# A change to a kernel

A Trainium2 kernel in raw Bass. Each change is traced through the code before it is run; then its result is given, and at the end why.

## The inputs

From the reference program:

~~~python
D_MODEL = 1024
BATCH = 1
SEQ = 256
DEPTH = 2
POOL_WINDOWS = (2, 4, 8, 16)
POOL_WIDTH = 512
POOL_GROUP = POOL_WIDTH // len(POOL_WINDOWS)
N_HEADS = 8
HEAD_DIM = 64
ATTN_WIDTH = N_HEADS * HEAD_DIM
MOBA_BLOCK = 256
MOBA_TOP_K = 3
Q_CHUNK = 64
ROPE_THETA = 10000.0
N_BRANCH = 2
IN_WIDTH = POOL_WIDTH + 3 * ATTN_WIDTH + N_BRANCH * D_MODEL
D_FF = 2816
EPS = 1e-6
NEG = -1e30
GDN_HEADS = 4
GDN_DK = 128
GDN_DV = 128
GDN_CONV = 4
GDN_CHUNK = 64
RET_HEADS = 4
RET_DK = 64
RET_DV = 128
RET_CHUNK = 64
DIL_HEADS = 4
DIL_DH = 128
DIL_PATTERNS = ((128, 1), (512, 4), (2048, 16))
DIFF_HEADS = 4
DIFF_DK = 64
DIFF_DV = 128
Q_BLOCK = 128
GDN_QK_W = GDN_HEADS * GDN_DK
GDN_V_W = GDN_HEADS * GDN_DV
GDN_CONV_W = 2 * GDN_QK_W + GDN_V_W
RET_QK_W = RET_HEADS * RET_DK
RET_V_W = RET_HEADS * RET_DV
IN0_SPLITS = (GDN_CONV_W, GDN_V_W, GDN_HEADS, GDN_HEADS, RET_QK_W, RET_QK_W, RET_V_W, RET_V_W)
IN0_W = sum(IN0_SPLITS)
MIX0_W = GDN_V_W + RET_V_W
def setup_inputs(seed=0):
    out = dict(first_inputs(seed))
    for name, value in second_inputs(seed + 1).items():
        if name != "x":
            out[name + "_2"] = value
    return out
def setup_inputs(seed=0):
    import zlib
    import numpy as np
    out = dict(_drawn_inputs(seed))
    spreads = {}
    factors = {'q_norm': 3.072,
     'k_norm': 2.902,
     'l0_ffn1_norm_2': 6.898,
     'l0_mix_norm_2': 3.474,
     'l0_gdn_norm_2': 8.0,
     'l0_ffn2_norm_2': 8.0,
     'l1_ffn1_norm_2': 8.0,
     'l1_mix_norm_2': 15.443,
     'l1_lambda_q1_2': 3.592,
     'l1_lambda_k1_2': 7.087,
     'l1_lambda_k2_2': 8.0,
     'l1_diff_norm_2': 200.0,
     'l1_ffn2_norm_2': 31.612,
     'final_norm_2': 24.286}
    for name, (base, spread) in spreads.items():
        noise = np.random.default_rng([zlib.crc32(name.encode()), seed]).standard_normal(out[name].shape)
        drawn = base * np.exp(spread * noise) if base else spread * noise
        out[name] = jnp.asarray(drawn.astype(out[name].dtype))
    for name, factor in factors.items():
        out[name] = (out[name] * factor).astype(out[name].dtype)
    return out
~~~

## The kernel

This version passes the check below. Parts that the changes do not touch are left out, as marked.

~~~python
from contextlib import ExitStack
import math
from concourse import mybir
F32 = mybir.dt.float32
F32R = mybir.dt.float32r
ALU = mybir.AluOpType
ACT = mybir.ActivationFunctionType
AX_X = mybir.AxisListType.X
P = 128
SEQ = 256
TT = SEQ // P
D = 1024
# ... lines 13 to 46 left out
def build(nc, program, t):
# ... lines 48 to 60 left out
    with ExitStack() as ctx:
        def sb(name, shape, dt=F32):
# ... lines 63 to 65 left out
        bank = [ctx.enter_context(nc.psum_tensor(f"bank{i}", [P, 512], F32)) for i in range(8)]
# ... lines 67 to 72 left out
        ident, gain = ident_gain[:, 0:P], ident_gain[:, P:]
# ... lines 74 to 140 left out
        y_done = sem("pool_product_done")
# ... lines 142 to 160 left out
        M = {name: sem("delta_" + name) for name in (
            "ba_hi", "ba_split", "ba_t_done", "ba_t_copied", "ba_done", "abs_ready", "exps_ready", "softplus_ready", "g_ready", "ug_ready", "sums_done",
            "gcum_copied", "e4_ready", "rstd_diag", "rstd_row_done", "rstd_row_ready", "diff_done", "diff_ready", "decay_ready", "row_exp",
            "ct_scaled", "ct_ready", "conv_ready", "co_ready", "q_squared", "ssq_done", "a_ready", "co_turned", "kd_ready", "kc_ready", "vb_ready",
# ... lines 165 to 171 stand in the diff
        diff_normed = sem("diff_normed")
        mean_ready = sem("mean_square_ready")
        rstd_ready = sem("rstd_ready")
        half_ready = sem("minus_half_ready")
# ... lines 176 to 204 left out
        def retention_probs(h):
            buf = G["pr"] if h < 2 else G["decay_oa"]
            return buf[:, (h % 2) * 384:(h % 2) * 384 + 384]
        def psum3(b, k):
            return bank[b][:, :].rearrange("p (k q) -> p k q", k=k)
        A = carve(dict(probs=768, probs_t=768, u=1024, q=1024, k=1024, v=1024, sq=1024, rot=1024, qt=1024,
                       kt=1024, gates=4096, pool_w=512, pool_scale=4, qk_norm=128, pool_mean=1536,
                       mask=384, rope=256, rope_g=512, qa=1024, minus_one=2))
        B = carve(dict(probs=768, probs_t=768, cq=1024, ck=1024, cv=1024, dq=1024, dk=1024, dv=1024, rot=1024, rot_q=1024,
                       cqt=1024, ckt=1024, qa=1024, dkt=1024, diff=1024, sq=1024, prod=256,
# ... lines 215 to 228 stand in the diff
        qk_m = mats(xn[:, 1, :])
        state = gate[:, :, :].rearrange("p t c -> p (t c)").rearrange("p (h e) -> p h e", h=4)
        v_new = hid[:, :, :].rearrange("p t c -> p (t c)").rearrange("p (h e) -> p h e", h=4)
        A_PARAMS = ("pool_w", "pool_scale", "qk_norm", "pool_mean", "mask", "rope")
# ... lines 233 to 238 left out
        def _(sp):
            def load_x(j):
                tt, cols = j // 2, slice((j % 2) * 512, (j % 2 + 1) * 512)
# ... lines 242 to 260 left out
            for i, j in enumerate((0, 1, 3)):
                tt, cols = j // 2, slice((j % 2) * 512, (j % 2 + 1) * 512)
# ... lines 263 to 266 left out
        def _(pool):
# ... lines 268 to 284 left out
            def rotate_cq(k):
# ... lines 286 to 288 left out
                b = lambda v: v.unsqueeze(2).broadcast_to([P, TT, 4, v.shape[2]])
# ... lines 290 to 295 left out
            def norm_map(g, i, n):
                pool.wait_ge(exp_done, g + 1)
                pr = A["probs"][:, (g % 2) * 384:(g % 2) * 384 + 384]
                nc.gpsimd.tensor_tensor(expsum[:, 1, :, i], expsum[:, 0, :, i], A["minus_one"], ALU.pow).then_inc(sum_inverted, 1)
                pool.wait_ge(sum_inverted, n + 1)
                for tt, cols in enumerate((slice(0, P), slice(P, 3 * P))):
                    ins = nc.gpsimd.tensor_scalar(pr[:, cols], pr[:, cols], expsum[:, 1, tt, i:i + 1], None, ALU.mult)
                ins.then_inc(map_normed, 1)
            def load_dil_diff():
                for name in B_PARAMS:
                    src = t["b_" + name]
                    pool.dma_start(B[name], src.to_broadcast([P, src.shape[1]]) if src.shape[0] == 1 else src).then_inc(params_in, 16)
            def load_delta_ret():
# ... lines 309 to 314 stand in the diff
                h0 = head_norm0[k]
                per_head = lambda v: v.rearrange("p (n w) -> p n w", w=P)
                head_rstd(h0, 8)
                head_rstd(h0 + 1, 8)
                pool.wait_ge(act_evac, evac0[k] + 8)
                gz = per_head(G["gz"])
                nc.gpsimd.tensor_tensor(gz, gz, G["gdn_norm"].unsqueeze(1).broadcast_to([P, 8, P]), ALU.mult).then_inc(M["gz_ready"], 1)
# ... lines 322 to 360 left out
        def _(act):
            def split_hi(m, s, first_in_slot=False):
                if m == 0:
                    for q in range(1, 4):
                        part = slice(q * 512, (q + 1) * 512)
                        act.wait_ge(first_landed[q], 16)
                        nc.scalar.activation(w_hi[0][:, part], w_raw[0][:, part], ACT.Copy).then_inc(
# ... lines 368 to 389 left out
            def xt_high(turn, norm=None, halves=range(4)):
                for j in halves:
# ... lines 392 to 396 left out
                    if norm is None:
                        nc.scalar.activation(xt_hi[:, 4 * g:4 * g + 4, toks], psum3(4 + j, 4), ACT.Copy).then_inc(xt_hi_done, 1)
# ... lines 399 to 482 left out
            def exp_map(g, i):
                act.wait_ge(max_ready, g + 1)
                pr = A["probs"][:, (g % 2) * 384:(g % 2) * 384 + 384]
# ... lines 486 to 494 left out
            def pair_high(src, dst):
                nc.scalar.activation(dst[0], psum3(src, 2), ACT.Copy).then_inc(bt_hi_done, 1)
# ... lines 497 to 502 left out
            def pool_attn(k, i):
                n0, e0, g0 = first_piece[k], evac0[k], map0[k]
                u, q, kk, v = (tok(A[name]) for name in ("u", "q", "k", "v"))
                for p in range(PIECES["pool_attn"]):
# ... lines 507 to 517 left out
                    if p == 5:
# ... lines 519 to 523 left out
                        act.wait_ge(y_done, i + 1)
# ... lines 525 to 551 left out
            def delta_ret(k):
# ... lines 553 to 581 left out
                def square_output(tt):
                    act.wait_ge(M["o_done"], tt + 1)
# ... lines 584 to 590 left out
                for p in range(PIECES["delta_ret"]):
# ... lines 592 to 609 left out
                    if p == 4:
                        take_tokens(0, 2, tok(G["rqk_ob"]), ACT.Copy)
                        act.wait_ge(M["diff_ready"], 1)
                        nc.scalar.activation(G["decay_oa"], G["decay_oa"], ACT.Exp).then_inc(M["decay_ready"], 1)
# ... lines 614 to 641 left out
                    if p == 12:
# ... lines 643 to 648 left out
                        act.wait_ge(M["ds_done"], 1)
                        nc.scalar.activation(state.rearrange("p h e -> p (h e)"), bank[5][:, :], ACT.Copy).then_inc(M["s_ready"], 1)
# ... lines 651 to 771 left out
        def _(dve):
            steps = [0]
            def link(ins):
                steps[0] += 1
                ins.then_inc(dve_step, 1)
                dve.wait_ge(dve_step, steps[0])
            def split_lo(m, s):
                if isinstance(m, int) and m == 0:
                    for q in range(1, 4):
                        part = slice(q * 512, (q + 1) * 512)
                        dve.wait_ge(hi_done if q == 3 else first_hi, 1 if q == 3 else q)
                        nc.vector.tensor_tensor(w_lo[0][:, part], w_raw[0][:, part], w_hi[0][:, part].bitcast(F32),
                                                ALU.subtract).then_inc(lo_done if q == 3 else first_lo, 1)
                    return
                if isinstance(m, int) and m == 1:
                    for h in range(2):
                        part = slice(h * 1024, (h + 1) * 1024)
                        dve.wait_ge(hi_done if h else second_hi, 2 if h else 1)
                        nc.vector.tensor_tensor(w_lo[1][:, part], w_raw[1][:, part], w_hi[1][:, part].bitcast(F32),
                                                ALU.subtract).then_inc(lo_done if h else second_lo, 1)
                    return
                dve.wait_ge(hi_done, m + 1)
                nc.vector.tensor_tensor(w_lo[s][:, :], w_raw[s][:, :], w_hi[s][:, :].bitcast(F32),
                                        ALU.subtract).then_inc(lo_done, 1)
# ... lines 796 to 802 left out
            def split_opening():
                dve.wait_ge(first_landed[0], 16)
                link(nc.vector.tensor_copy(w_hi[0][:, 0:512], w_raw[0][:, 0:512]))
                nc.vector.tensor_tensor(w_lo[0][:, 0:512], w_raw[0][:, 0:512], w_hi[0][:, 0:512].bitcast(F32),
                                        ALU.subtract).then_inc(first_lo, 1)
            def xt_low(turn, norm=None, halves=range(4)):
                for j in halves:
# ... lines 810 to 814 left out
                    if norm is None:
                        nc.vector.tensor_tensor(xt_lo[:, 4 * g:4 * g + 4, toks], psum3(4 + j, 4),
                                                xt_hi[:, 4 * g:4 * g + 4, toks].bitcast(F32), ALU.subtract).then_inc(xt_lo_done, 1)
# ... lines 818 to 829 left out
            def ffn(f, k):
# ... lines 831 to 848 left out
                def ht_low(c):
                    dve.wait_ge(ht_hi_done, c + (NCH * f + 1))
                    nc.vector.tensor_tensor(hidden_parts(c)[1], hid_t.rearrange("p (k q) -> p k q", k=2),
                                            hidden_parts(c)[0].bitcast(F32), ALU.subtract).then_inc(ht_lo_done, 1)
# ... lines 853 to 954 left out
            def delta_ret(k):
# ... lines 956 to 958 left out
                th = lambda v: v.unsqueeze(2).broadcast_to([P, 8, P])
                flat = lambda v: v.rearrange("p t h q -> p (t h) q")
                each = lambda v: v.unsqueeze(1).broadcast_to([P, 8, P])
                beta, e4, gc, scal = gates[:, 56:64], G["e4"], G["gc"], G["scal"]
                conv = G["conv"]
                tab = G["rope"].rearrange("p (c t d) -> p c t d", c=2, t=TT)
                ret = G["ret"].rearrange("p (h q) -> p h q", h=4)
                decay = per_head(G["decay_oa"])
                def scale_channels(i):
                    dve.wait_ge(used, n0 + CONV_PIECES[i] + 2)
                    b0 = 2 if i == 2 else 0
                    row = rstd_row.unsqueeze(1).broadcast_to([P, 2, SEQ])
                    for b in range(2):
                        ins = nc.vector.tensor_tensor(ct[i % 2][:, 2 * b:2 * b + 2, 3:259], psum3(b0 + b, 2), row, ALU.mult)
                    ins.then_inc(M["ct_scaled"], 1)
                def convolve(i, taps=(0, 1, 2)):
                    for j in taps:
# ... lines 976 to 982 left out
                        if j < 2:
                            link(ins)
                        else:
                            ins.then_inc(M["conv_ready"], 1)
                def key_scalars():
                    dve.wait_ge(M["ssq_done"], 1)
                    dve.wait_ge(M["e4_ready"], 1)
                    link(nc.vector.tensor_scalar(hstat[:, 0, 0:8], bank[6][:, 0:8], EPS, None, ALU.add))
                    nc.vector.reciprocal(hstat[:, 1, 0:8], hstat[:, 0, 0:8]).then_inc(hmean_ready, 1)
                    dve.wait_ge(hmean_ready, h0 + 1)
                    link(nc.vector.tensor_tensor(scal[:, 0:8], beta, hstat[:, 1, 0:8], ALU.mult))
# ... lines 994 to 996 left out
                    dve.wait_ge(M["rs_done"], 1)
                    nc.vector.tensor_scalar(scal[:, 16:24], bank[0][:, 400:408], EPS, P * EPS, ALU.add, ALU.mult)
                def mask_by_token(out, b0):
                    for n in range(8):
# ... lines 1001 to 1020 stand in the diff
                    nc.vector.scalar_tensor_tensor(out=pr[:, 0:SEQ], in0=bank[h % 2][:, 0:SEQ], scalar=0.125,
                                                   in1=ret[:, h, :], op0=ALU.mult, op1=ALU.mult)
                    nc.vector.scalar_tensor_tensor(out=pr[:, SEQ:384], in0=bank[h % 2][:, SEQ:384], scalar=0.125,
                                                   in1=ret[:, h, 0:P], op0=ALU.mult, op1=ALU.mult).then_inc(M["rs_ready"], 1)
                def second_side():
                    dve.wait_ge(M["vw_done"], 1)
                    for h in range(4):
                        ins = nc.vector.scalar_tensor_tensor(out=mats(G["u"])[:, 1, h, :], in0=psum3(4, 4)[:, h, :], scalar=e4[:, 4 + h:5 + h],
                                                             in1=mats(G["vb"])[:, 1, h, :], op0=ALU.mult, op1=ALU.add)
                    ins.then_inc(M["rhs_ready"], 1)
                def output_mean(tt):
                    dve.wait_ge(hsq_done, h0 + 3 + tt)
                    cols = slice(4 * tt, 4 * tt + 4)
                    nc.vector.scalar_tensor_tensor(out=hstat[:, 1, cols], in0=hstat[:, 0, cols], scalar=1.0 / P,
                                                   in1=scal[:, 16 + 4 * tt:20 + 4 * tt], op0=ALU.mult, op1=ALU.add).then_inc(hmean_ready, 1)
                def norm_output(tt):
                    dve.wait_ge(hrstd_ready, h0 + 3 + tt)
                    if tt == 0:
                        dve.wait_ge(M["gz_ready"], 1)
                    for h in range(4):
                        at = slice((4 * tt + h) * P, (4 * tt + h + 1) * P)
                        ins = nc.vector.scalar_tensor_tensor(out=G["decay_oa"][:, at], in0=psum3(6 + tt, 4)[:, h, :],
# ... lines 1043 to 1046 left out
                nc.vector.tensor_tensor(ba_parts[:, :, 8:16], G["ba"].rearrange("p (k c) -> p k c", k=KT), ba_parts[:, :, 0:8].bitcast(F32), ALU.subtract).then_inc(M["ba_split"], 1)
                dve.wait_ge(rstd_ready, TT * (k + 1))
                for tt in range(TT):
                    ins = nc.vector.tensor_scalar(rstd_diag[:, tt * P:(tt + 1) * P], ident[:, :], stat[:, 2, tt:tt + 1], None, ALU.mult)
                ins.then_inc(M["rstd_diag"], 1)
                last = PIECES["delta_ret"] - 1
                for p in range(PIECES["delta_ret"]):
# ... lines 1054 to 1063 left out
                        siblings(4)
                        convolve(2, (2,))
                    if p == 11:
                        siblings(5)
                        decay_scores(2)
# ... lines 1069 to 1074 stand in the diff
                    if p == 1:
                        dve.wait_ge(M["ba_t_done"], 1)
                        nc.vector.tensor_copy(G["rt"][0:16, SEQ:2 * SEQ], bank[4][0:16, 0:SEQ]).then_inc(M["ba_t_copied"], 1)
                        dve.wait_ge(M["ba_done"], 1)
                        parts = bank[5][:, 256:288].rearrange("p (t c) -> p t c", t=TT)
                        ba = G["ba"][:, 0:16].rearrange("p (t c) -> p t c", t=TT)
                        link(nc.vector.tensor_copy(ba, parts[:, :, 0:8]))
                        link(nc.vector.tensor_tensor(ba, ba, parts[:, :, 8:16], ALU.add))
                        g2 = lambda a: gates[:, a:a + 8].rearrange("p (t h) -> p t h", t=TT)
                        dt = G["alog_dt"][:, 4:8]
                        nc.vector.tensor_tensor(g2(40), ba[:, :, 0:4], stat[:, 2, :].unsqueeze(2).broadcast_to([P, TT, 4]), ALU.mult)
# ... lines 1086 to 1088 left out
                        link(ins)
                        link(nc.vector.tensor_scalar(gates[:, 8:16], gates[:, 0:8], -1.0, None, ALU.mult))
# ... lines 1091 to 1094 left out
                        link(nc.vector.scalar_tensor_tensor(out=gates[:, 8:16], in0=gates[:, 0:8], scalar=0.0,
                                                            in1=gates[:, 24:32], op0=ALU.max, op1=ALU.add))
                        ea = gates[:, 32:36].unsqueeze(1).broadcast_to([P, TT, 4])
                        link(nc.vector.scalar_tensor_tensor(out=g2(0), in0=g2(8), scalar=-1.0, in1=ea, op0=ALU.mult, op1=ALU.mult))
                        link(nc.vector.tensor_scalar(gates[:, 48:56], gates[:, 48:56], 1.0, None, ALU.add))
                        nc.vector.reciprocal(beta, gates[:, 48:56]).then_inc(M["g_ready"], 1)
                        nc.vector.tensor_tensor(per_head(G["decay_oa"]), G["before"].unsqueeze(1).broadcast_to([P, 8, P]),
# ... lines 1102 to 1106 left out
                    if p == 3:
                        dve.wait_ge(M["diff_done"], 1)
                        dve.wait_ge(M["gcum_copied"], 1)
                        for i in range(8):
                            ins = nc.vector.scalar_tensor_tensor(out=decay[:, i, :], in0=psum3(6 + i // 4, 4)[:, i % 4, :],
                                                                 scalar=gc[:, i:i + 1], in1=G["below"], op0=ALU.subtract, op1=ALU.add)
                        ins.then_inc(M["diff_ready"], 1)
                        convolve(0)
                    if p == 4:
                        dve.wait_ge(act_evac, e0 + 2)
                        rope(heads(G["rqk_ob"]), heads(G["rg"]), tab[:, 0], tab[:, 1], 64).then_inc(qk_ready, 1)
                    if p == 5:
# ... lines 1119 to 1122 left out
                        mask_by_token(at_m, 4).then_inc(M["at_ready"], 1)
                    if p == 6:
                        for tt in range(TT):
                            dve.wait_ge(M["at_turned"], tt + 1)
# ... lines 1127 to 1135 stand in the diff
                        dve.wait_ge(M["qk_done"], 1)
                        mask_by_token(qk_m, 2).then_inc(M["qk_masked"], 1)
                        dve.wait_ge(M["row_exp"], 1)
                        qd = G["qdt"].rearrange("p (h q) -> p h q", h=4)
# ... lines 1140 to 1152 left out
                    if p == 13:
# ... lines 1154 to 1156 left out
                        nc.vector.tensor_tensor(G["rqk_ob"], G["rqk_ob"], G["rg"], ALU.mult).then_inc(M["half_normed"], 1)
# ... lines 1158 to 1170 left out
            def dil_diff(k):
                n0, e0, g0, rp = first_piece[k], evac0[k], map0[k], rope0[k]
                tab = B["rope"].rearrange("p (c t d) -> p c t d", c=2, t=TT)
# ... lines 1174 to 1177 left out
                def rotate(name, j, tables, w):
                    dve.wait_ge(act_evac, e0 + 2 * j + 2)
                    rope(heads(B[name], w), heads(B["rot"], w), tables[:, 0], tables[:, 1], w).then_inc(qk_ready, 1)
                def take_pair(h):
                    dve.wait_ge(pv_done, g0 + 2 * h + 2)
                    i = 2 * h
                    link(nc.vector.reciprocal(expsum[:, 1, :, i:i + 2], expsum[:, 0, :, i:i + 2]))
                    second = expsum[:, 1, :, i + 1]
                    link(nc.vector.tensor_scalar(second, second, lam[:, 5:6], None, ALU.mult))
                    for tt in range(TT):
                        prod = B["prod"][:, tt * P:(tt + 1) * P]
                        link(nc.vector.tensor_scalar(prod, bank[7][:, tt * 256 + P:tt * 256 + 256],
# ... lines 1190 to 1193 left out
                def lambda_sums():
                    pairs = B["lambdas"].rearrange("p (m w d) -> p m w d", m=2, w=2)
                    prods = B["prod"][:, 0:128].rearrange("p (m d) -> p m d", m=2)
                    link(nc.vector.tensor_tensor(prods, pairs[:, :, 0], pairs[:, :, 1], ALU.mult))
                    nc.vector.tensor_reduce(lam[:, 0:2], prods, AX_X, ALU.add).then_inc(lam_sums, 1)
                    link(nc.vector.tensor_scalar(B["diff_norm"], B["diff_norm"], 1.0 - LAMBDA_INIT, None, ALU.mult))
# ... lines 1200 to 1282 left out
            def rope(x, rot, cos, sin, w):
# ... lines 1284 to 1289 left out
            def soft(g, scale, mask):
                pr = A["probs"][:, (g % 2) * 384:(g % 2) * 384 + 384]
# ... lines 1292 to 1298 left out
                nc.vector.tensor_reduce(negmax[:, g % 2, 1:2], pr[:, P:3 * P], AX_X, ALU.max, negate=True).then_inc(max_ready, 1)
# ... lines 1300 to 1306 left out
            def pair_low(c, src, dst):
                dve.wait_ge(bt_hi_done, c + 1)
                nc.vector.tensor_tensor(dst[1], psum3(src, 2), dst[0].bitcast(F32), ALU.subtract).then_inc(bt_lo_done, 1)
# ... lines 1310 to 1320 left out
            def pool_attn(k, i):
                n0, g0, c0, o0 = first_piece[k], map0[k], head_norm0[k], out0[k]
                rg = A["rope_g"].rearrange("p (w c t d) -> p w c t d", w=2, c=2, t=TT)
# ... lines 1324 to 1326 left out
                def rotate(which, name):
                    head_scale(c0 + which, 16, 64, A[name].rearrange("p (n w) -> p n w", w=64))
                    rope(heads(A[name]), heads(A["rot"]), rg[:, which, 0], rg[:, which, 1], 64).then_inc(qk_ready, 1)
# ... lines 1330 to 1416 left out
        def _(pe):
# ... lines 1418 to 1627 left out
            def values_of_pair(g, bank_half, v0, v1):
                pe.wait_ge(pt_ready, g + 2)
                for tt, (k0, lo) in enumerate(((0, 0), (SEQ, P))):
                    for odd in range(2):
                        out = bank[7][64 * odd:64 * odd + 64, bank_half * SEQ + lo:(bank_half + 1) * SEQ]
                        turned = A["probs_t"][:, odd * 384 + k0:odd * 384 + k0 + SEQ - lo]
                        ins = nc.tensor.matmul(out, (v0, v1)[tt][:, 64 * odd:64 * odd + 64], turned, start=tt == 0, stop=tt == 1,
                                               skip_group_check=True)
                        if tt:
                            ins.then_inc(pv_done, 1)
            def pool_attn(k, i):
# ... lines 1639 to 1666 left out
                for p in range(16):
# ... lines 1668 to 1684 left out
                    if p == 5:
# ... lines 1686 to 1689 left out
                        ins.then_inc(y_done, 1)
# ... lines 1691 to 1720 left out
            def delta_ret(k):
                n0, e0 = first_piece[k], evac0[k]
                rt = G["rt"].rearrange("p (c q) -> p c q", c=4)
                qdt, kd, kc = (G[name].rearrange("p (h q) -> p h q", h=4) for name in ("qdt", "kd", "kc"))
                vb, uu, rv = mats(G["vb"]), mats(G["u"]), mats(G["rv"])
                sq = G["u"].rearrange("p (c q) -> p c q", c=4)
                mm = nc.tensor.matmul
                def product_ba():
                    pe.wait_ge(M["ba_split"], 1)
                    pe.wait_ge(xt_lo_done, 4 * turn0[k] + 4)
                    for kt_ in range(KT):
                        mm(bank[4][0:16, 0:SEQ], ba_parts[:, kt_, :], xt_hi[:, kt_, :], start=kt_ == 0, stop=False, skip_group_check=True)
                        ins = mm(bank[4][0:8, 0:SEQ], ba_parts[:, kt_, 0:8], xt_lo[:, kt_, :], start=False, stop=kt_ == KT - 1, skip_group_check=True)
                    ins.then_inc(M["ba_t_done"], 1)
                def turn_ba():
                    pe.wait_ge(M["ba_t_copied"], 1)
                    for tt in range(TT):
                        ins = nc.tensor.transpose(bank[5][:, 256 + tt * 16:272 + tt * 16], G["rt"][0:16, SEQ + tt * P:SEQ + (tt + 1) * P],
                                                  ident[0:16, 0:16])
                    ins.then_inc(M["ba_done"], 1)
                def spread_rstd():
                    pe.wait_ge(M["rstd_diag"], 1)
                    mm(bank[4][:, 256:512], G["ones"], rstd_diag, start=True, stop=True).then_inc(M["rstd_row_done"], 1)
                def sum_decays():
                    pe.wait_ge(M["g_ready"], 1)
                    for i, m in enumerate((G["before"], G["after"])):
                        ins = mm(bank[5][:, 8 * i:8 * i + 8], m, G["gates"][:, 0:8], start=True, stop=True)
                    ins.then_inc(M["sums_done"], 1)
                def decay_differences():
                    pe.wait_ge(M["ug_ready"], 1)
                    for tt in range(TT):
                        ins = mm(bank[6 + tt][:, :], G["ones"], G["decay_oa"][:, tt * 512:(tt + 1) * 512], start=True, stop=True)
                    ins.then_inc(M["diff_done"], 1)
                def square_sums(out):
                    for tt in range(TT):
                        for h in range(4):
                            c = 4 * tt + h
                            ins = mm(out[:, c:c + 1], sq[:, h, tt * P:(tt + 1) * P], G["ones"][:, 0:1], start=True, stop=True)
                    ins.then_inc(M["ssq_done"], 1)
                def channel_products(rhs, b0, done):
                    for tt in range(TT):
                        a = slice(tt * P, (tt + 1) * P)
                        for h in range(4):
                            ins = mm(bank[b0 + tt][:, h * P:(h + 1) * P], co[0][:, h, a], rhs[:, h, a], start=True, stop=True)
                    ins.then_inc(M[done], 1)
                def turn_channels(src, b0, tiles):
                    for tt in range(tiles):
                        for c in range(4):
                            ins = nc.tensor.transpose(bank[b0 + tt][:, c * P:(c + 1) * P], src[:, c, tt * P:(tt + 1) * P], ident[:, :])
                    ins.then_inc(M["co_turned"], 1)
                def turn_system():
                    pe.wait_ge(M["at_ready"], 1)
                    for t2 in range(TT):
                        for h in range(4):
                            ins = nc.tensor.transpose(bank[4 + t2][:, h * P:(h + 1) * P], at_m[:, t2, h, :], ident[:, :])
                        ins.then_inc(M["at_turned"], 1)
# ... lines 1777 to 1797 stand in the diff
                    if h >= 2:
                        pe.wait_ge(M["rs_ready"], h - 1)
                    mm(b[:, 0:SEQ], rt[rows, 2 + c, 0:P], rt[rows, c, 0:SEQ], start=True, stop=True)
                    mm(b[:, SEQ:384], rt[rows, 2 + c, P:SEQ], rt[rows, c, P:SEQ], start=True, stop=True).then_inc(M["rs_done"], 1)
                def retention_outputs():
                    for h in range(4):
                        pr, cols = retention_probs(h), slice(h * P, (h + 1) * P)
                        mm(bank[2][:, cols], pr[:, 0:P], rv[:, 0, h, :], start=True, stop=True)
                        mm(bank[3][:, cols], pr[:, P:2 * P], rv[:, 0, h, :], start=True, stop=False)
                        ins = mm(bank[3][:, cols], pr[:, 2 * P:3 * P], rv[:, 1, h, :], start=False, stop=True)
                    ins.then_inc(M["ro_done"], 1)
                def per_head_1(out, lhs, rhs, start):
                    for h in range(4):
# ... lines 1811 to 1821 stand in the diff
                    pe.wait_ge(M["s_ready"], 1)
                    pe.wait_ge(M["kc_ready"], 1)
                    per_head_1(bank[4], lambda h: kc[:, h, :], lambda h: state[:, h, :], True).then_inc(M["vw_done"], 1)
                    pe.wait_ge(M["qd_ready"], 1)
                    per_head_1(bank[7], lambda h: qdt[:, h, :], lambda h: state[:, h, :], True)
                def second_tile_solved():
                    pe.wait_ge(M["rhs_ready"], 1)
                    per_head_1(bank[5], lambda h: inv_t[:, 1, h, :], lambda h: uu[:, 1, h, :], True).then_inc(M["v_done"], 1)
                def second_tile_own():
                    pe.wait_ge(M["vn_ready"], 1)
                    per_head_1(bank[7], lambda h: qk_m[:, 1, h, :], lambda h: v_new[:, h, :], False).then_inc(M["o_done"], 1)
                def channels_piece(i, half):
# ... lines 1834 to 1838 left out
                    for c in range(4):
                        out = psum3(b0 + c // 2, 2)[:, c % 2, :]
                        for q in range(4):
                            kt_ = 4 * half + q
                            cols = slice(q * 512 + c * P, q * 512 + (c + 1) * P)
                            args = dict(skip_group_check=True)
                            mm(out, w_hi[s][:, cols], xt_hi[:, kt_, :], start=kt_ == 0 and c % 2 == 0, stop=False, **args)
                            mm(out, w_hi[s][:, cols], xt_lo[:, kt_, :], start=False, stop=False, **args)
                            ins = mm(out, w_lo[s][:, cols], xt_hi[:, kt_, :], start=False, stop=kt_ == KT - 1, **args)
# ... lines 1848 to 1850 left out
                def tokens_piece(i, half):
# ... lines 1852 to 1854 left out
                    for tt in range(TT):
                        if p == 0:
                            pe.wait_ge(xt_lo_done, 4 * turn0[k] + 2 * tt + 1)
                        a = slice(tt * P, (tt + 1) * P)
# ... lines 1859 to 1974 left out
                def before(tt):
# ... lines 1976 to 1989 left out
            def dil_diff(k):
# ... lines 1991 to 2039 left out
                def before(tt):
# ... lines 2041 to 2094 left out
def up_pieces(w, cols):
    import numpy as np
# ... lines 2097 to 2100 left out
def ffn_pieces(w_up, w_down):
    import numpy as np
    ups = []
    for c in range(NCH):
        cols = np.r_[c * CH:(c + 1) * CH, DFF + c * CH:DFF + (c + 1) * CH]
# ... lines 2106 to 2111 left out
def first_block_pieces(a, i):
    w = a["w_in"][i]
    u, q, k, v, gl = w[:, :512], w[:, 512:1024], w[:, 1024:1536], w[:, 1536:2048], w[:, 2048:]
    out = [up_pieces(m, slice(None)) for m in (u, q, k, v)]
    out += [up_pieces(gl, slice(c * 512, (c + 1) * 512)) for c in range(4)]
    return out + [down_pieces(a[name][i]) for name in ("w_branch_pool", "w_branch_attn", "w_out")]
def rope_table(width):
    import numpy as np
    half = width // 2
    inv = np.float32(1.0) / np.power(np.float32(10000.0), np.arange(half, dtype=np.float32) * np.float32(2.0 / width))
    ang = (np.arange(SEQ, dtype=np.float32)[:, None] * inv.astype(np.float32)[None, :]).astype(np.float64)
    cos, sin = np.cos(ang), np.sin(ang)
    tab = np.stack([np.concatenate([cos, cos], 1), np.concatenate([-sin, sin], 1)])
    return tab.reshape(2, TT, P, width).transpose(2, 0, 1, 3).reshape(P, -1).astype(np.float32)
def two_tiles(m):
    import numpy as np
    return np.concatenate([m[:P, :P], m[P:, :]], 1)
def pool_means():
    import numpy as np
    out = []
    for w in (2, 4, 8, 16):
        m = np.zeros((SEQ, SEQ), np.float64)
# ... lines 2134 to 2138 left out
        out.append(np.concatenate([mt[:P, :], mt[P:, P:]], 1))
    return np.concatenate(out, 1).astype(np.float32)
def dil_diff_pieces(w, w_out):
    out = [up_pieces(w, slice(c * 512, (c + 1) * 512)) for c in (3, 4, 5, 0, 1, 2)]
    return out + [down_pieces(w_out[512:]), down_pieces(w_out[:512])]
def delta_ret_pieces(w, w_out):
    k, q, rqk, v, rv, rg, gz = (up_pieces(w, slice(c, c + 512)) for c in (512, 0, 2056, 1024, 2568, 3080, 1536))
    out = [rqk[0:1], k, rqk[1:2], q, v, rv, rg, gz]
    return out + [down_pieces(w_out[512:]), down_pieces(w_out[:512])]
def delta_ret_constants():
# ... lines 2149 to 2156 stand in the diff
    return {"g_ones": f(np.ones((P, P))), "g_before": f(i <= j), "g_after": f(i > j),
            "g_below": f(np.where(i <= j, 0.0, NEG)), "g_level": np.concatenate(levels, 1), "g_sides": np.concatenate(sides, 1),
            "g_ret": np.concatenate(ret, 1), "g_rope": rope_table(64), "g_zeros": np.zeros((P, 12), np.float32)}
def constants():
    import numpy as np
    q, k = np.arange(SEQ)[:, None], np.arange(SEQ)[None, :]
    causal = two_tiles(np.where(k <= q, 0.0, NEG).astype(np.float32))
    dist = q - k
    count = ((dist >= 0) & (dist <= 128)) + 0.0 + ((dist >= 0) & (dist % 4 == 0)) + ((dist >= 0) & (dist % 16 == 0))
    log_count = two_tiles(np.where(count > 0, np.log(np.maximum(count, 1)), NEG).astype(np.float32))
# ... lines 2167 to 2169 left out
def kernel(**inputs):
    import numpy as np
    import concourse.bacc as bacc
    from concourse.bass_utils import run_bass_kernel_spmd
    a = {k: np.asarray(v) for k, v in inputs.items()}
# ... lines 2175 to 2182 left out
    weights = np.concatenate([m for phase in phases for m in phase])
    conv = np.concatenate([a["l0_conv_w_2"][:, c:c + 512] for c in (512, 0, 1024)], 1)
    all_gains = np.stack(gains + [a["final_norm_2"]]).reshape(-1, KT, P).transpose(2, 0, 1).reshape(P, -1)
    arrays = {"x": a["x"].reshape(SEQ, D), "weights": weights,
              "ident_gain": np.concatenate([np.eye(P, dtype=np.float32), all_gains[:, :KT]], 1), "gains": all_gains[:, KT:],
# ... lines 2188 to 2190 left out
              "g_alog_dt": np.concatenate([a["l0_a_log_2"], a["l0_dt_bias_2"]])[None, :],
              "g_ba": a["l0_w_in_2"][:, 2048:2056].reshape(KT, P, 8).transpose(1, 0, 2).reshape(P, KT * 8),
              "b_lambdas": np.concatenate([a["l1_lambda_" + n + "_2"] for n in ("q1", "k1", "q2", "k2")])[None, :],
# ... lines 2194 to 2196 left out
              "a_qk_norm": np.concatenate([a["q_norm"], a["k_norm"]], 1).reshape(2, 1, 128),
# ... lines 2198 to 2202 left out
    for name in arrays:
        arrays[name] = np.ascontiguousarray(arrays[name])
        tensors[name] = nc.dram_tensor(name + "_dram", arrays[name].shape, mybir.dt.from_np(arrays[name].dtype), kind="ExternalInput").ap()
# ... lines 2206 to 2209 left out
~~~

## The check

Each version is built for the chip and then run in the instruction-level simulator with its race detector on. The run must end, and the outputs must be finite and agree with the reference within bounds. A version can fail by a data race, a semaphore race, a deadlock, NaN or inf, wrong values, a read of memory that it has not written, or a refusal by the build. The simulator fills memory that was never written with NaN and refuses most reads of bytes that still belong to an earlier tile.

## Change 1, to the kernel above

~~~diff
--- before.py
+++ after.py
@@ -165,7 +165,7 @@
             "at_done", "at_ready", "at_turned", "sides_ready", "qk_done", "qk_masked", "qd_ready",
             "t1_done", "t1_masked", "y_done", "x_updated", "u_done", "u_ready", "rhs_ready", "v_done",
             "rqk_turned", "rqk_ready", "rs_done", "rs_ready", "ro_done", "ro_ready", "half_normed", "vw_done", "vn_ready",
-            "ds_done", "s_ready", "o_done", "gz_ready")}
+            "ds_done", "s_ready", "o_done", "gz_ready", "corner_zero")}
         ba_parts = sb("ba_parts", [P, KT, 16], F32R)
         lam_sums = sem("lambda_sums")
         lam_exp = sem("lambda_exponentials")
@@ -215,14 +215,17 @@
                        mask=384, mask_dil=384, rope=256, rope_wide=512, lambdas=256, diff_norm=128, lam=8))
         B_PARAMS = ("mask", "mask_dil", "rope", "rope_wide", "lambdas", "diff_norm")
         G = carve(dict(ct_co=4120, kd=512, kc=512, qdt=512, u=1024, vb=1024, gz=1024, rqk_ob=1024, rv=1024,
-                       rg=1024, decay_oa=1024, rt=1024, pr=768, mixed=1024, inv_t=1024, prod1=1024,
-                       ones=128, before=128, after=128, below=128, level=896, sides=768, ret=1024, rope=256,
+                       rg=1024, decay_oa=1024, rt=1024, pr=768, mixed=512, inv_t=1024, prod1=512, inv_c=512,
+                       ones=128, before=128, after=128, below=128, level=448, sides=448, ret=1024, rope=256,
                        gdn_norm=128, conv=48, alog_dt=8, ba=64, gates=64, e4=16, gc=8, scal=24))
         G_PARAMS = ("ones", "before", "after", "below", "level", "sides", "ret", "rope", "gdn_norm", "conv", "alog_dt", "ba")
         ct = [G["ct_co"][:, i * 1036:(i + 1) * 1036].rearrange("p (c q) -> p c q", c=4) for i in range(2)]
         co = [G["ct_co"][:, 2072 + i * 1024:2072 + (i + 1) * 1024].rearrange("p (c q) -> p c q", c=4) for i in range(2)]
         mats = lambda v: v.rearrange("p (t h q) -> p t h q", t=TT, h=4)
-        mixed, inv_t, prod1 = (mats(G[name]) for name in ("mixed", "inv_t", "prod1"))
+        inv_t = mats(G["inv_t"])
+        blocks = lambda v: v.rearrange("p (n q) -> p n q", q=64)
+        mixed, prod1, inv_c = (blocks(G[name]) for name in ("mixed", "prod1", "inv_c"))
+        upper_half, lower_half = slice(0, 64), slice(64, P)
         rstd_diag = G["rt"][:, 0:SEQ]
         rstd_row = gate[:, 0, :]
         at_m = mats(xn[:, 0, :])
@@ -309,6 +312,8 @@
                 for name in G_PARAMS:
                     src = t["g_" + name]
                     pool.dma_start(G[name], src.to_broadcast([P, src.shape[1]]) if src.shape[0] == 1 else src).then_inc(params_in, 16)
+                pool.memset(inv_t[lower_half].rearrange("p t h q -> p (t h) q")[:, :, 0:64], 0.0).then_inc(M["corner_zero"], 1)
+                pool.wait_ge(M["corner_zero"], 1)
                 for c in ct:
                     pool.dma_start(c[:, :, 0:3], t["g_zeros"].rearrange("p (c q) -> p c q", c=4)).then_inc(params_in, 16)
             def delta_ret(k):
@@ -1001,20 +1006,27 @@
                         ins = nc.vector.scalar_tensor_tensor(out=flat(out)[:, n, :], in0=psum3(b0 + n // 4, 4)[:, n % 4, :],
                                                              scalar=scal[:, n:n + 1], in1=decay[:, n, :], op0=ALU.mult, op1=ALU.mult)
                     return ins
-                def side(l):
-                    return G["sides"][:, (l - 1) * P:l * P]
-                def four(v):
-                    return v.unsqueeze(1).broadcast_to([P, 4, P])
+                def mask8(name, at, rows=slice(0, P)):
+                    m = G[name][rows, at * 64:(at + 1) * 64]
+                    return m.unsqueeze(1).broadcast_to([m.shape[0], 8, 64])
                 def siblings(l):
-                    for tt in range(TT):
-                        dve.wait_ge(M["t1_done"], TT * (l - 1) + tt + 1)
-                        nc.vector.scalar_tensor_tensor(out=prod1[:, tt], in0=psum3(4 + tt, 4), scalar=-1.0, in1=four(G["level"][:, l * P:(l + 1) * P]),
-                                                       op0=ALU.mult, op1=ALU.mult).then_inc(M["t1_masked"], 1)
+                    dve.wait_ge(M["t1_done"], l)
+                    if l < 6:
+                        ins = nc.vector.scalar_tensor_tensor(out=prod1, in0=psum3(4, 8), scalar=-1.0, in1=mask8("level", 1 + l),
+                                                             op0=ALU.mult, op1=ALU.mult)
+                    else:
+                        ins = nc.vector.tensor_scalar(prod1[upper_half], psum3(4, 8)[upper_half], -1.0, None, ALU.mult)
+                    ins.then_inc(M["t1_masked"], 1)
                 def update(l):
-                    for tt in range(TT):
-                        dve.wait_ge(M["y_done"], TT * (l - 1) + tt + 1)
-                        out, part = (mixed[:, tt], side(l + 1)) if l < 6 else (inv_t[:, tt], G["before"])
-                        nc.vector.tensor_tensor(out, psum3(6 + tt, 4), four(part), ALU.mult).then_inc(M["x_updated"], 1)
+                    dve.wait_ge(M["y_done"], l)
+                    if l < 6:
+                        ins = nc.vector.tensor_tensor(mixed, psum3(6, 8), mask8("sides", l), ALU.mult)
+                    else:
+                        ins = nc.vector.tensor_copy(flat(inv_t)[upper_half, :, lower_half], psum3(5, 8)[upper_half])
+                    ins.then_inc(M["x_updated"], 1)
+                def keep_diagonal():
+                    for rows in (upper_half, lower_half):
+                        nc.vector.tensor_tensor(flat(inv_t)[rows, :, rows], psum3(6, 8)[rows], mask8("sides", 6, rows), ALU.mult)
                 def decay_scores(h):
                     dve.wait_ge(M["rs_done"], h + 1)
                     pr = retention_probs(h)
@@ -1069,6 +1081,7 @@
                         decay_scores(3)
                     if p == 12:
                         siblings(6)
+                        keep_diagonal()
                         update(6)
                     if p not in (13, 14, last):
                         ahead(n0 + p)
@@ -1127,9 +1140,11 @@
                             a = xn[:, 0, tt * 512:(tt + 1) * 512]
                             ins = nc.vector.tensor_tensor(a, a, bank[4 + tt][:, :], ALU.add)
                         link(ins)
-                        link(nc.vector.tensor_tensor(flat(inv_t), flat(at_m), each(G["level"][:, 0:P]), ALU.mult))
-                        link(nc.vector.tensor_tensor(flat(inv_t), each(ident[:, :]), flat(inv_t), ALU.subtract))
-                        nc.vector.tensor_tensor(flat(mixed), flat(inv_t), each(side(1)), ALU.mult).then_inc(M["sides_ready"], 1)
+                        for rows in (upper_half, lower_half):
+                            ins = nc.vector.tensor_tensor(inv_c[rows], flat(at_m)[rows, :, rows], mask8("level", 1, rows), ALU.mult)
+                        link(ins)
+                        link(nc.vector.tensor_tensor(inv_c, mask8("level", 0), inv_c, ALU.subtract))
+                        nc.vector.tensor_tensor(mixed, inv_c, mask8("sides", 0), ALU.mult).then_inc(M["sides_ready"], 1)
                         convolve(1)
                     if p == 8:
                         siblings(2)
@@ -1777,21 +1792,27 @@
                 def place_inverse():
                     pe.wait_ge(M["sides_ready"], 1)
                     pe.wait_ge(M["kd_ready"], 1)
-                    for tt in range(TT):
-                        mm(bank[6 + tt][:, :], ident[:, :], inv_t[:, tt].rearrange("p h q -> p (h q)"), start=True, stop=True, skip_group_check=True)
+                    mm(bank[6][:, :], ident[:, :], G["inv_c"], start=True, stop=True, skip_group_check=True)
                 def level_a(l):
-                    for tt in range(TT):
-                        if l > 1:
-                            pe.wait_ge(M["x_updated"], TT * (l - 2) + tt + 1)
-                        for h in range(4):
-                            ins = mm(bank[4 + tt][:, h * P:(h + 1) * P], at_m[:, tt, h, :], mixed[:, tt, h, :], start=True, stop=True)
-                        ins.then_inc(M["t1_done"], 1)
+                    if l > 1:
+                        pe.wait_ge(M["x_updated"], l - 1)
+                    system = at_m.rearrange("p t h q -> p (t h) q")
+                    for n in range(8):
+                        if l < 6:
+                            for rows in (upper_half, lower_half):
+                                ins = mm(psum3(4, 8)[rows, n, :], system[rows, n, rows], mixed[rows, n, :], start=True, stop=True)
+                        else:
+                            ins = mm(psum3(4, 8)[upper_half, n, :], system[lower_half, n, upper_half], mixed[lower_half, n, :], start=True, stop=True)
+                    ins.then_inc(M["t1_done"], 1)
                 def level_b(l):
-                    for tt in range(TT):
-                        pe.wait_ge(M["t1_masked"], TT * (l - 1) + tt + 1)
-                        for h in range(4):
-                            ins = mm(bank[6 + tt][:, h * P:(h + 1) * P], mixed[:, tt, h, :], prod1[:, tt, h, :], start=False, stop=True, skip_group_check=True)
-                        ins.then_inc(M["y_done"], 1)
+                    pe.wait_ge(M["t1_masked"], l)
+                    for n in range(8):
+                        if l < 6:
+                            for rows in (upper_half, lower_half):
+                                ins = mm(psum3(6, 8)[rows, n, :], mixed[rows, n, :], prod1[rows, n, :], start=False, stop=True, skip_group_check=True)
+                        else:
+                            ins = mm(psum3(5, 8)[upper_half, n, :], mixed[upper_half, n, :], prod1[upper_half, n, :], start=True, stop=True)
+                    ins.then_inc(M["y_done"], 1)
                 def retention_scores(h):
                     c, rows = h // 2, slice(64 * (h % 2), 64 * (h % 2) + 64)
                     b = bank[h % 2]
@@ -1811,11 +1832,11 @@
                         ins = mm(out[:, h * P:(h + 1) * P], lhs(h), rhs(h), start=start and h == 0, stop=True, skip_group_check=True)
                     return ins
                 def solved():
-                    pe.wait_ge(M["x_updated"], 11)
+                    pe.wait_ge(M["x_updated"], 6)
+                    pe.wait_ge(M["corner_zero"], 1)
                     per_head_1(bank[4], lambda h: inv_t[:, 0, h, :], lambda h: vb[:, 0, h, :], True).then_inc(M["u_done"], 1)
                 def first_tile():
                     pe.wait_ge(M["u_ready"], 1)
-                    pe.wait_ge(M["x_updated"], 12)
                     per_head_1(bank[5], lambda h: kd[:, h, :], lambda h: uu[:, 0, h, :], True).then_inc(M["ds_done"], 1)
                     per_head_1(bank[6], lambda h: qk_m[:, 0, h, :], lambda h: uu[:, 0, h, :], True).then_inc(M["o_done"], 1)
                 def second_tile_state():
@@ -2149,8 +2170,10 @@
     import numpy as np
     i, j = np.arange(P)[:, None], np.arange(P)[None, :]
     f = lambda m: np.asarray(m, np.float32)
-    levels = [f((i ^ j) >> l == 1) for l in range(6)] + [f((i >> 6) < (j >> 6))]
-    sides = [f((i >> l == j >> l) & np.where((i >> l) % 2 == 0, i >= j, i <= j)) for l in range(1, 7)]
+    ic, jc = i & 63, np.arange(64)[None, :]
+    levels = [f(ic == jc)] + [f((ic ^ jc) >> l == 1) for l in range(6)]
+    sides = [f((ic >> l == jc >> l) & np.where((ic >> l) % 2 == 0, ic >= jc, ic <= jc)) for l in range(1, 6)]
+    sides += [f(np.where(i < 64, ic >= jc, ic <= jc)), f(ic <= jc)]
     gamma = 1.0 - 2.0 ** (-5.0 - np.arange(4, dtype=np.float64))
     d = np.arange(SEQ)[None, :] - np.arange(P)[:, None]
     ret = [f(np.where(d >= 0, g ** np.maximum(d, 0), 0.0)) for g in gamma]
~~~

### Trace

1. The diff, hunk by hunk.
- Semaphore `corner_zero` is added to `M`.
- The carve of `G` shrinks `mixed`, `prod1`, `level` and `sides`, and adds `inv_c=512`. `mixed`, `prod1` and `inv_c` become [128, 8, 64] views, and `inv_t` stays [128, 2, 4, 128].
- Pool gains a memset of `inv_t[lower_half]`, columns 0:64 of each matrix, and a wait on it.
- The DVE helpers `mask8`, `siblings`, `update` and `keep_diagonal` replace the per-tile loops, on banks 4, 5 and 6.
- p == 12 calls `keep_diagonal()`.
- The start of the inverse builds `inv_c` and `mixed`.
- PE `level_a` and `level_b` work in 64-row halves on banks 4, 6 and 5, and `place_inverse` is one matmul into bank 6.
- `solved` waits `x_updated` 6 and `corner_zero`; `first_tile` loses a wait.
- The host tables `levels` and `sides` become seven 64-column masks each.

2. Do the table sizes match the carve? `levels` is one identity plus six, 7 x 64 = 448. `sides` is five plus two, also 448. Every entry is (128, 64): `np.where(i < 64, ic >= jc, ic <= jc)` broadcasts (128,1) with (1,64). `siblings(l)` uses level index 1 + l, for l = 5 index 6, the last. `update(l)` uses sides index l, for l = 5 index 5. `keep_diagonal` uses index 6. All are in range, and the two carves lose 1280 columns net.

3. Are the masks the old ones, restricted to the 64-blocks? Old `siblings(l)` used `(i ^ j) >> l == 1`; for l of 1 to 5 that holds only inside a 64-block, and `ic`, `jc` give the same bits. Old `update(l)` used `side(l + 1)`, list index l. Index 5 was l = 6, where `(i >> 6) % 2` is 0 for i < 64; the new `np.where(i < 64, ...)` says the same. The start uses level index 1, which is (ic ^ jc) == 1, subtracted from the identity, then sides index 0. That agrees.

4. Does level 6 compute the same product? Old: t1[i,j] = sum over k of at_m[k,i] mixed[k,j], kept only for i < 64 and j >= 64. `mixed` was block diagonal, so k >= 64. New: lhsT `system[lower_half, n, upper_half]`, rhs `mixed[lower_half, n, :]`, output on partitions 0:64. Then `prod1[upper_half]` is -t1, and `level_b(6)` forms mixed[upper].T @ prod1[upper], the upper right block. The old sum added it to a zero block of Y, so a fresh `start=True` in bank 5 is equivalent. It goes to `flat(inv_t)[upper_half, :, lower_half]`. The old final mask `before` (i <= j) is all ones there, is `ic <= jc` on the diagonal blocks, and zero in the lower left, which the memset supplies. All four quarters of `inv_t` have a writer.

5. Do the accumulation bits hold? `place_inverse` issues one matmul into bank 6, 128 partitions by 512 columns, `start=True`, so every bit is set. `level_b(1)` to `level_b(5)` write with `start=False` to the half's own partitions and add. Level a uses `start=True` sixteen times in bank 4 for l of 1 to 5, eight times for l = 6; each clears bits over its two quadrants but not data (the Trainium skill's PSUM page), and nothing accumulates there. In `level_b(6)` eight `start=True` writes in bank 5 likewise only overwrite.

6. Can the two halves collide in one bank? The upper matmul has operands and output at partition 0, the lower at 64, so they are different row tiles and different column tiles. The PSUM page quotes a vendor rule against different row tiles in one bank at once; its measured collision is for one bank and one quadrant. Here the quadrants are 0–1 and 2–3, disjoint. In level 6 only one row tile runs at a time. Within a level no same-quadrant pair of row tiles appears.

7. Counts, first trip. DVE increments `sides_ready`; PE places the inverse, then `level_a(1)` raises `t1_done` to 1. `siblings(1)` waits 1 and raises `t1_masked` to 1; `level_b(1)` waits 1, raises `y_done` to 1; `update(1)` raises `x_updated` to 1. Middle, l = 4: `level_a` waits `x_updated` 3, `siblings` waits `t1_done` 4, `update` waits `y_done` 4. Last, l = 6: `level_a` waits 5, `update(6)` raises `x_updated` to 6, and `solved` waits 6. No printed wait exceeds its total. Waits in left-out lines cannot be checked.

8. Are reuses ordered? `update(l)` overwrites `mixed` after `y_done` l, when both PE readers have finished. `level_a(l+1)` rewrites bank 4 after `x_updated` l, which follows `siblings(l)` on DVE. `level_b(l+1)` writes bank 6 after `t1_masked` l+1, which follows the read in `update(l)`. `keep_diagonal` reads bank 6 after `update(5)` waited `y_done` 5, while PE may run `level_b(6)` in bank 5: a different bank. This explains the move to bank 5.

9. Does dropping `x_updated` 12 expose `first_tile`? It writes bank 5 (read by `update(6)`) and bank 6 (read by `keep_diagonal`). Both reads precede or carry `x_updated` 6, on which `solved` already waited earlier on PE. `solved` writes bank 4, last read by `siblings(6)`. Covered. Bank 5's earlier contents, the turned system, were read before `sides_ready`.

10. Are the DVE operands legal? `inv_c[rows]` takes `flat(at_m)[rows, :, rows]` and `mask8("level", 1, rows)`: both SBUF inputs start in the same quadrant, 0 or 64. `keep_diagonal` has one PSUM and one SBUF input on the same rows. `psum3(4, 8)` is [128, 8, 64], matching the masks. Read-after-write on `inv_c` passes through `link(ins)` on the second half, then `link` on the subtraction before `mixed` reads it; the two half writes run in order on DVE's FIFO. `keep_diagonal` and `update(6)` write disjoint columns.

11. Does the memset touch live bytes? `inv_t` sits at columns 15128–16152 of the carve, where `A` holds `pool_mean` and part of `mask`. The caller's wait before `load_delta_ret` is left out. But the DMAs there already overwrite `ct` (A's probs and u) and columns held by `qa` and `minus_one`, and the reads of `pool_mean` and `mask` come before the last read of `minus_one`. Pool waits on `corner_zero` before issuing the `ct` DMAs, so `params_in` also carries the memset; PE waits on `corner_zero` in `solved`. Pool may write SBUF at partition 64.

12. Does the moved layout hurt `load_dil_diff`? With the printed `B`, its parameters cover about 16128–18056. They overlapped old `inv_t`, needed until `second_tile_solved`; they now also overlap `below` and `level`, whose printed reads end earlier. `ret` and later names stay above.

13. Weighing: the algebra, counts, banks and masks all agree. The riskiest new access is the Pool memset into an aliased region; `pe.wait_ge(M["corner_zero"], 1)` closes its reader side, while the caller's wait is unseen. Next is the two-half writing into one bank, closed by the disjoint quadrants. The forecast is a pass.

Verdict before the run: it passes the check (chance of passing: 84 in 100).

### Result

The version passed the check. It also gave the right result on a Trainium2 chip.

## Why change 1 passed

A near version failed with a data race:

~~~text
RaceCondition: Serialization hazard (Pool instruction with Q7 core 0 writing SBUF partitions 64-79 then Pool instruction with Q7 core 4 writing SBUF partitions 64-79): the earlier instruction is Pool instruction #105 and engine Pool is only synchronized with Pool instructions through #92 when the current instruction issues; two Q7 cores both reading, or both writing, the same 16 SBUF partitions at the same time can corrupt data and hang the Pool engine (seen on trn2 hardware). Make the Pool engine wait for the earlier instruction's completion before it issues the current one.
Earlier instruction:
[cut]
~~~

From that version to this one:

~~~diff
--- before.py
+++ after.py
@@ -314,4 +314,5 @@
                     pool.dma_start(G[name], src.to_broadcast([P, src.shape[1]]) if src.shape[0] == 1 else src).then_inc(params_in, 16)
                 pool.memset(inv_t[lower_half].rearrange("p t h q -> p (t h) q")[:, :, 0:64], 0.0).then_inc(M["corner_zero"], 1)
+                pool.wait_ge(M["corner_zero"], 1)
                 for c in ct:
                     pool.dma_start(c[:, :, 0:3], t["g_zeros"].rearrange("p (c q) -> p c q", c=4)).then_inc(params_in, 16)
~~~

The most fragile addition is the Pool memset on `inv_t[lower_half]`, which starts at partition 64. Q7 cores are counted from the operand's start partition, so its core 0 writes partitions 64-79. In a Pool instruction starting at partition 0, those partitions belong to core 4.

The GPSIMD page says consecutive Pool instructions are no barrier between cores, and that a wait on the earlier instruction's completion semaphore is needed where a Pool instruction reads partitions that a different core wrote in the preceding one. The message adds that two cores both writing the same 16 partitions can corrupt data and hang Pool, a hazard seen on trn2.

The near version differs only by lacking `pool.wait_ge(M["corner_zero"], 1)`. There the message has core 0 and then core 4 writing 64-79, with Pool synchronized only through #92 when #105 was the earlier instruction. #105 is the memset by that difference: core 0 writes 64-79 only where the operand starts at partition 64, and the one added line, a wait on the memset's completion, removes the fault. The later instruction is not named; it is likely a full-width Pool instruction. The `corner_zero` wait in `solved` is on PE and orders nothing on Pool. In the passing version Pool itself waits at once, so every later Pool instruction issues after the memset completes. The kernel before the change had no such memset.

The rest holds in the code: the four level semaphores each count from one to six, and `keep_diagonal` reads bank 6 while `level_b(6)` writes bank 5.

The trace in hindsight. The forecast was right; its reasons closed the algebra, banks and counts, but only part of the real risk. Step 11 credited the Pool wait with ordering the `ct` DMAs and never asked about two Q7 cores; step 13 named `pe.wait_ge(M["corner_zero"], 1)` as closing the reader side, which is true but does not order Pool.

Step 2, "the two carves lose 1280 columns net": `level` and `sides` lose 448 + 320 = 768; 1280 is the loss of all of `G`. Step 12, "16128–18056": the parameters end at 18048, since `lam` is not in `B_PARAMS`. Step 10, "disjoint columns": the lower pass of `keep_diagonal` writes columns 64:128 of each matrix, as `update(6)` does; the two are disjoint because they write partitions 64-127 and 0-63.

Steps 11 and 12 rested on left-out caller waits; the pass found no race there. The chip result is consistent with step 6 on two row tiles in separate quadrants.

To carry over. When a change adds a Pool compute instruction whose operand starts at a partition other than 0, check that Pool itself has a wait on its completion, or an explicit drain, before a Pool instruction with another start in which a different Q7 core also reads, or also writes, the same 16 partitions; a wait on another engine alone does not serve.
